# A change to a kernel

A Trainium2 kernel in Tile for eight cores. Each change is traced through the code before it is run; then its result is given, and at the end why.

## The inputs

From the reference program:

~~~python
D_MODEL = 2048
BATCH = 1
SEQ = 256
DEPTH = 1
CHUNK = 64
LEFT_CHUNKS = 8
BAND = (LEFT_CHUNKS + 1) * CHUNK
MEM_LEN = 256
A_HEADS = 16
A_HEAD_DIM = 64
A_WIDTH = A_HEADS * A_HEAD_DIM
MAX_REL = 128
B_HEADS = 16
QK_NOPE = 128
QK_ROPE = 64
V_HEAD = 128
Q_LORA = 512
KV_LORA = 512
ROPE_THETA = 10000.0
B_WIDTH = B_HEADS * V_HEAD
Q_BLOCK = 128
X_HEADS = 4
X_HEAD_DIM = D_MODEL // X_HEADS
D_FF = 5504
N_BRANCH = 2
IN_SPLITS = (A_WIDTH, 2 * A_WIDTH, 3 * A_WIDTH, 3 * A_WIDTH + Q_LORA,
             3 * A_WIDTH + Q_LORA + KV_LORA + QK_ROPE)
IN_COLS = 3 * A_WIDTH + Q_LORA + KV_LORA + QK_ROPE + N_BRANCH * D_MODEL
ALPHA = (2.0 * DEPTH) ** 0.25
BETA = (8.0 * DEPTH) ** -0.25
LN_EPS = 1e-5
RMS_EPS = 1e-6
NEG_INF = -1e30
kernel_name = 'hybrid_chunked_mla_macaron_deepnorm'
~~~

The reference program's inputs, by name, type and shape, before any split over the cores:

~~~text
x: bfloat16 [1, 256, 2048]
mem: bfloat16 [1, 256, 2048]
ffn1_w_in: bfloat16 [1, 2048, 11008]
ffn1_w_out: bfloat16 [1, 5504, 2048]
ln_ffn1_g: bfloat16 [1, 2048]
ln_ffn1_b: bfloat16 [1, 2048]
w_in: bfloat16 [1, 2048, 8256]
gate_bias: bfloat16 [1, 4096]
rel_bias: bfloat16 [1, 16, 257]
q_a_norm: bfloat16 [1, 512]
w_q_b: bfloat16 [1, 512, 3072]
kv_a_norm: bfloat16 [1, 512]
w_kv_b: bfloat16 [1, 512, 4096]
w_o_a: bfloat16 [1, 1024, 2048]
w_o_b: bfloat16 [1, 2048, 2048]
w_out: bfloat16 [1, 2048, 2048]
ln_mix_g: bfloat16 [1, 2048]
ln_mix_b: bfloat16 [1, 2048]
mem_ln_g: bfloat16 [1, 2048]
mem_ln_b: bfloat16 [1, 2048]
w_xq: bfloat16 [1, 2048, 2048]
w_xkv: bfloat16 [1, 2048, 4096]
w_xo: bfloat16 [1, 2048, 2048]
ln_x_g: bfloat16 [1, 2048]
ln_x_b: bfloat16 [1, 2048]
ffn2_w_in: bfloat16 [1, 2048, 11008]
ffn2_w_out: bfloat16 [1, 5504, 2048]
ln_ffn2_g: bfloat16 [1, 2048]
ln_ffn2_b: bfloat16 [1, 2048]
~~~

## The kernel

This version passes the check below. Parts that the changes do not touch are left out, as marked.

~~~python
import numpy as np
import concourse.bass as bass
from concourse import mybir
BF = mybir.dt.bfloat16
F32 = mybir.dt.float32
F16 = mybir.dt.float16
I32 = mybir.dt.int32
ACT = mybir.ActivationFunctionType
ALU = mybir.AluOpType
AX = mybir.AxisListType
GROUPS = [list(range(8))]
ALL = ("core_a", "core_b", "hbm")
PAIRS = ("core_a", "core_b")
ALPHA = float(2.0 ** 0.25)
NEG = -1e30
D = 2048
def input_shard_spec():
    return {
        "ffn1_w_out": (None, ALL, None),
        "ffn2_w_out": (None, ALL, None),
        "rel_bias": (None, ALL, None),
        "w_q_b": (None, None, ALL),
# ... lines 23 to 30 left out
def _tables():
    inv = 1.0 / (10000.0 ** (np.arange(0, 64, 2, dtype=np.float32) / 64))
    ang = np.arange(256, dtype=np.float32)[:, None] * inv[None, :]
    cos, sin = np.cos(ang), np.sin(ang)
    rope = np.concatenate([cos, cos, -sin, sin], axis=1).astype(np.float32)
    p = np.arange(128)
    ident = np.eye(128, dtype=np.float32)
    flip = ident[::-1].copy()
    blk = (p[:, None] % 16 == p[None, :] % 16).astype(np.float32) / D
    return rope, np.concatenate([ident, flip, blk], axis=1)
def kernel(tc, ins, outs):
# ... lines 42 to 48 left out
    window = []
    done = {}
    now = [0.0]
    dclk = [1.0]
    def arrive(key):
        done[key] = dclk[0] + 2.0
    def ld(dst, src):
        inst = sp.dma_start(out=dst, in_=src)
        size = float(np.prod(dst.shape)) * (2 if dst.shape[-1] >= 256 or dst.shape[-1] == 48 else 3.66)
        limit, total = (3.2e6 if len(window) < 24 else 1.15e6), size
        for earlier, amount in reversed(window):
            total += amount
            if total > limit:
                tc.add_manual_dep(
                    inst.ins,
                    earlier.ins.name,
                    mybir.DependencyInfo(mybir.DependencyClass.Sync, mybir.DependencyReason.DATA),
                    reason="load window",
                )
                break
        window.append((inst, size))
        dclk[0] = max(dclk[0], now[0]) + size / 330e3
        return inst
    with (
# ... lines 73 to 76 left out
        tc.sbuf_pool(name="tmp1", bufs=1) as t1p,
        tc.psum_pool(name="acc", bufs=6) as pacc,
        tc.psum_pool(name="tps", bufs=2) as ptp,
        tc.tile_pool(name="dr", bufs=1, space=bass.MemoryType.DRAM) as drp,
    ):
        rs_rx = [rx.tile([128, 8, 258], F16, name=f"rs_rx{h}") for h in range(2)]
        h_all = [rx.tile([128, 8, 16, 16], F16, name=f"h_all{h}") for h in range(2)]
        lat_all = rs_rx
        o_all = [rx.tile([128, 8, 384], F16, name=f"o_all{h}") for h in range(2)]
        m_all = rx.tile([128, 8, 512], F16, name="m_all")
        f_rx = [m_all[:].rearrange("p a b -> p (a b)")[:, bass.ts(h, D)] for h in range(2)]
        h_lo = [o_all[h][:, :, 0:256] for h in range(2)]
        shared = [t[:] for t in (*rs_rx, *h_all, *o_all, m_all)]
        const_f = cp.tile([128, 384], F32, name="const_f")
        act.dma_start(out=const_f[:], in_=const_d[:, :])
        ident = cp.tile([128, 128], BF, name="ident")
        flip = cp.tile([128, 128], BF, name="flip")
        dve.tensor_copy(ident[:], const_f[:, 0:128])
        identh = cp.tile([128, 128], F16, name="identh")
# ... lines 96 to 99 left out
        xh = wp.tile([128, 2, D], BF, name="xh", tag="s8a")
        w1 = ins["ffn1_w_in"][0].rearrange("(k p) n -> p k n", p=128)
        w2 = ins["ffn2_w_in"][0].rearrange("(k p) n -> p k n", p=128)
        def ffn_in_tile(name, c, w, step=4):
            t = wp.tile([128, 4, 1392], BF, name=f"{name}{c}", tag=f"fi{c}")
            for kk in range(0, 4, step):
                ts = slice(kk, kk + step)
                ks = slice(4 * c + kk, 4 * c + kk + step)
                ld(t[:, ts, 0:704], w[:, ks, bass.ds(pid * 688, 704)])
                ld(t[:, ts, 704:752], w[:, ks, bass.ds(pid * 688 + 6144, 48)])
                ld(t[:, ts, 752:1392], w[:, ks, bass.ds(pid * 688 + 5504, 640)])
            return t
        def small(dst, src):
            dclk[0] += 0.25
            sp.dma_start(out=dst, in_=src)
        own_x = cp.tile([128, 2, 256], BF, name="own_x")
        own_m = cp.tile([128, 2, 256], BF, name="own_m")
        ln_gb = {}
        def load_gb(nm):
            t = cp.tile([128, 2, 256], BF, name=f"gb_{nm}")
            for i, c in enumerate(("g", "b")):
                v = ins[f"{nm}_{c}"][0]
                small(t[:, i, :], bass.AP(v.tensor, v.offset, [[256, 8], [0, 16], [1, 256]]))
            ln_gb[nm] = t
        gain_d = drp.tile([1024], BF, name="gain_d")
        lgb = cp.tile([128, 1], BF, name="lgb")
        lg = cp.tile([128, 1], F32, name="lg")
        gbias = cp.tile([128, 4], BF, name="gbias")
        gbh = cp.tile([128, 4], F32, name="gbh")
        ext = drp.tile([2, 384], BF, name="ext")
        rel = ins["rel_bias"][0]
        rel_s = cp.tile([2, 384], BF, name="rel_s")
        rel_f = cp.tile([2, 1], F32, name="rel_f")
        hank = cp.tile([128, 2, 2, 128], BF, name="hank")
        rope_t = cp.tile([128, 2, 128], F32, name="rope_t")
        def small0():
            for g in range(2):
                small(own_m[:, g, :], ins["mem"][0][bass.ts(g, 16), :].rearrange("t (c f) -> c t f", c=8))
            load_gb("mem_ln")
            arrive("small")
        def small1():
            small(rel_s[:, 0:257], rel[:, :])
            small(gain_d[0:512], ins["q_a_norm"][0])
            small(gain_d[512:1024], ins["kv_a_norm"][0])
            for i in range(2):
                small(
                    gbias[:, 2 * i : 2 * i + 2],
                    ins["gate_bias"][0][bass.ds(pid * 256 + 2048 * i, 256)].rearrange("(m p) -> p m", p=128),
                )
        def small2():
            for h in range(2):
                small(
                    own_x[:, h, :],
                    x[bass.ds(pid * 16 + 128 * h, 16), :].rearrange("t (c f) -> c t f", c=8),
                )
            small(lgb[:], gain_d[bass.ds(pid * 128, 128)].rearrange("(p o) -> p o", o=1))
            load_gb("ln_ffn1")
            dve.tensor_copy(lg[:], lgb[:])
            dve.tensor_scalar(gbh[:], gbias[:], 0.5, None, ALU.mult)
            dve.tensor_copy(rel_f[:], rel_s[:, 256:257])
            dve.tensor_scalar(rel_s[:, 257:384], rel_s[:, 129:256], 0.0, rel_f[:, 0:1], ALU.mult, ALU.add)
        def small3():
            small(ext[:], rel_s[:])
            load_gb("ln_mix")
        def small4():
            small(rope_t[:], rope_d[:, :].rearrange("(h p) f -> p h f", p=128))
            load_gb("ln_x")
            for hd in range(2):
                for far in range(2):
                    e = ext[hd : hd + 1, 0:128]
                    small(hank[:, hd, far, :], bass.AP(e.tensor, e.offset + 1 + 128 * far, [[1, 128], [1, 128]]))
            load_gb("ln_ffn2")
        w1i = []
        for c in range(4):
            for h in range(2):
                ld(xh[:, h, bass.ts(c, 512)], x[bass.ts(h, 128), bass.ts(c, 512)])
            w1i.append(ffn_in_tile("f1i", c, w1, 4 if c in (1, 2) else 2))
            arrive(f"w1i{c}")
            (small0, small1, small2, small3)[c]()
        def up_slice(m):
            return slice(752 + 128 * m, 880 + 128 * m)
        fo_rem = cp.tile([128, D], BF, name="fo_rem")
        pool_e.memset(fo_rem[:], 0.0)
        def ffn_out_tiles(name):
            w = ins[name][0]
            tiles = []
            ld(fo_rem[0:48, :], w[640:688, :])
            for k in range(5):
                t = wp.tile([128, D], BF, name=f"{name}{k}", tag=f"fo{k}")
                ld(t[:], w[bass.ts(k, 128), :])
                tiles.append(t)
            return tiles + [fo_rem]
# ... lines 192 to 194 left out
        maskh = cp.tile([128, 128], BF, name="maskh")
        pool_e.memset(maskh[:], 0.0)
        pool_e.memset(maskh[0:64, 0:64], NEG)
        ones = cp.tile([128, 1], F32, name="ones")
        pool_e.memset(ones[:], 1.0)
        kaz, qaT, vaz, kpz, zg = [], [], [], [], []
        for h in range(2):
            t = cp.tile([128, 2, 128], F16, name=f"kaz{h}")
            pool_e.memset(t[:], 0.0)
            kaz.append(t)
            t = cp.tile([128, 2, 128], F16, name=f"vaz{h}")
            pool_e.memset(t[:], 0.0)
            vaz.append(t)
            qaT.append(cp.tile([128, 128], F16, name=f"qaT{h}"))
            kpz.append(cp.tile([128, 2, 128], F16, name=f"kpz{h}"))
            zg.append(cp.tile([128, 4, 128], F16, name=f"zg{h}"))
        def newton_rsqrt16(v, n, tag):
            y = tp.tile([128, n], F32, name="nw_y", tag=f"nw_y{tag}")
            dve.tensor_scalar(y[:].bitcast(I32), v.bitcast(I32), -0.5, 1597463007.0, ALU.mult, ALU.add)
            for off in (-3.0, -12.0):
                a = tp.tile([128, n], F32, name="nw_a", tag=f"nw_a{tag}")
                if n == 1:
                    dve.scalar_tensor_tensor(a[:], y[:], v, y[:], ALU.mult, ALU.mult)
                else:
                    dve.tensor_tensor(a[:], y[:], y[:], ALU.mult)
                    dve.tensor_tensor(a[:], a[:], v, ALU.mult)
                y2 = tp.tile([128, n], F32, name="nw_y", tag=f"nw_y{tag}")
# ... lines 222 to 224 left out
        def scale_gain(nm):
            g = ln_gb[nm][:, 0, :]
            act.activation(g, g, ACT.Copy, scale=0.0625)
        def ln_core(tag, t, st, gb, dst, lo=None):
            junk = t1p.tile([128, 256], BF, name="ln_junk")
            act.activation(junk[:], t, ACT.Square, accum_out=st[:, 1:2])
            yield 0, 2.4, 0
            ps = ptp.tile([128, 2], F32, name="ln_ps", tag="tp")
            pe.matmul(ps[:], blk, st[:], start=True, stop=True)
            mv = t1p.tile([128, 2], F32, name="ln_mv", tag=f"ln_mv{tag}")
            dve.tensor_copy(mv[:], ps[:])
            nv = t1p.tile([128, 1], F32, name="ln_nv", tag=f"ln_nv{tag}")
            dve.scalar_tensor_tensor(nv[:], mv[:, 0:1], mv[:, 0:1], mv[:, 1:2], ALU.mult, ALU.subtract)
            v = t1p.tile([128, 1], F32, name="ln_v", tag=f"ln_v{tag}")
            dve.tensor_scalar(v[:], nv[:], -1.0, 1e-5, ALU.mult, ALU.add)
            u = t1p.tile([128, 256], F32, name="ln_u", tag=f"ln_u{tag}")
# ... lines 241 to 244 left out
            if lo is None:
                dve.scalar_tensor_tensor(dst, u[:], y[:], gb[:, 1, :], ALU.mult, ALU.add)
            else:
                dve.scalar_tensor_tensor(u[:], u[:], y[:], gb[:, 1, :], ALU.mult, ALU.add)
                dve.tensor_copy(dst, u[:])
                dve.tensor_tensor(lo, u[:], dst, ALU.subtract)
            yield 0, 0.6 if lo is None else 1.2, 0
            return u
        def transpose_rows(dst, src):
            ps = ptp.tile([128, 2, 128], F16, name="tr_ps", tag="tp")
            for s in range(2):
                pe.transpose(ps[:, s, :], src[:, bass.ts(s, 128)], identh[:])
            for s in range(2):
                dve.tensor_copy(
                    dst.rearrange("f t (c s) -> f s c t", s=2)[:, s],
                    ps[:, s, :].rearrange("f (c t) -> f c t", t=16),
                )
# ... lines 262 to 265 left out
        ):
            sems = list(cc.sems)
            def gather(dst, src, pat="R p f -> S p R f", **sizes):
                sem = sems.pop()
                inc = cc.remote_dma_broadcast_einops(dst, src, remote_sem=sem, repeat=pat, **(dict(sizes=sizes) if sizes else {}))
                cc.wait_inc(sem, inc, acquire=[dst])
                return sent(np.prod(src.shape) / 32768)
            def scatter(dst, src):
                sem = sems.pop()
                inc = cc.remote_dma_broadcast_einops(
                    dst, src, remote_sem=sem,
                    rearrange="R (S p) (c f) -> S (c p) R f", sizes=dict(p=16, c=8),
                )
                cc.wait_inc(sem, inc, acquire=[dst])
                return sent(1.0)
            def sent(size):
                wait = min(max(dclk[0] - now[0], 0.0), 2.0)
                dclk[0] = max(dclk[0], now[0]) + 1.46 * size
                return 0.9 + 0.5 * wait + 1.46 * size
            tasks = []
            def spawn(gen, rank=1):
                tasks.append([rank, now[0], gen, None])
            def run():
                while tasks:
                    live = []
                    for i, (rank, ready, _, need) in enumerate(tasks):
                        if need is not None:
                            if need not in done:
                                continue
                            ready = max(ready, done[need])
                        live.append((max(ready, now[0]), rank, i))
                    assert live, [t[3] for t in tasks]
                    when, _, i = min(live)
                    now[0] = when
                    task = tasks[i]
                    try:
# ... lines 302 to 305 left out
                    if isinstance(got, str):
                        task[3] = got
                    else:
                        now[0] += got[0]
                        task[0], task[1], task[3] = got[2], now[0] + got[1], None
            def hlo(hf, k):
                return h_lo[hf].rearrange("p r (t k) -> p r t k", k=16)[:, :, :, k]
            def hk(hf, k):
                return h_all[hf][:].rearrange("p r t k -> p (r t) k")[:, :, k]
            KO = (5, 0, 1, 2, 3, 4)
            KF = (*range(8, 16), *range(8))
            resid = [cp.tile([128, 256], F32, name=f"resid{h}") for h in range(2)]
            def swiglu(dst, g_ps, u_ps, rows, n):
                th = tp.tile([128, n], F16, name="sw_th", tag="sw_th")
                act.activation(th[0:rows, :], g_ps, ACT.Tanh, scale=0.5)
                s = tp.tile([128, n], F32, name="sw_s", tag="sw_s")
                dve.scalar_tensor_tensor(s[0:rows, :], th[0:rows, :], 1.0, g_ps, ALU.add, ALU.mult)
                dve.tensor_tensor(dst, s[0:rows, :], u_ps, ALU.mult)
            aT = cp.tile([128, 6, 256], F16, name="aT")
            pool_e.memset(aT[:, 5, :], 0.0)
            def row_out(hf, lhs, wts, rank):
                part = tp.tile([128, D], F16, name="part")
                n = len(lhs)
                for c in range(4):
                    ps = pacc.tile([128, 512], F32, name="ro_ps", tag="acc")
                    for k in range(n):
                        pe.matmul(ps[:], lhs[k], wts[k][:, bass.ts(c, 512)], start=(k == 0), stop=(k == n - 1))
                    act.copy(part[:, bass.ts(c, 512)], ps[:])
                    yield n * 0.263, 0, rank
                yield 0, scatter(rs_rx[hf][:, :, 0:256], part[:]), 0
            def row_out_early(hf, lhs, wts):
                part = tp.tile([128, D], F16, name="part")
                pss = [pacc.tile([128, 512], F32, name="ro_ps", tag="acc") for _ in range(4)]
                n = len(lhs)
                for k in range(n):
                    for c in range(4):
                        pe.matmul(pss[c][:], lhs[k], wts[k][:, bass.ts(c, 512)], start=(k == 0), stop=(k == n - 1))
                    yield 1.05, 0, 0.9
                for c in range(4):
                    if c % 2:
                        dve.tensor_copy(part[:, bass.ts(c, 512)], pss[c][:])
                    else:
                        act.copy(part[:, bass.ts(c, 512)], pss[c][:])
                yield 0, scatter(rs_rx[hf][:, :, 0:256], part[:]) + 0.6, 0
            def ln_stage(hf, scale, gb, last=False, split=False):
                rs = rs_rx[hf][:, :, 0:256]
                s1 = t1p.tile([128, 4, 256], F16, name="s1")
                dve.tensor_tensor(s1[:], rs[:, 0:4, :], rs[:, 4:8, :], ALU.add)
                s2 = t1p.tile([128, 2, 256], F16, name="s2")
                dve.tensor_tensor(s2[:], s1[:, 0:2, :], s1[:, 2:4, :], ALU.add)
                s3 = t1p.tile([128, 256], F16, name="s3")
                dve.tensor_tensor(s3[:], s2[:, 0, :], s2[:, 1, :], ALU.add)
                t = t1p.tile([128, 256], F32, name="ln_t", tag=f"ln_t{hf}")
                st = tp.tile([128, 2], F32, name="ln_st")
                dve.scalar_tensor_tensor(t[:], s3[:], scale, resid[hf][:], ALU.mult, ALU.add, accum_out=st[:, 0:1])
                hb = t1p.tile([128, 256], BF if last else F16, name="ln_hb", tag=f"ln_hb{hf}")
                lo = tp.tile([128, 256], F16, name="ln_lo") if split else None
                xn = yield from ln_core(hf, t[:], st, gb, hb[:], lo[:] if split else None)
                if last:
                    gather(f_rx[hf], hb[:].bitcast(F16), "R (c p) f -> S (R p) (c f)", c=8)
                    return
                hT = tp.tile([128, 16, 16], F16, name="ln_hT")
                transpose_rows(hT[:], hb[:])
                lat = gather(h_all[hf][:].rearrange("p r t k -> p r (t k)"), hT[:].rearrange("p t k -> p (t k)"))
                r = resid[hf]
                if split:
                    lT = tp.tile([128, 16, 16], F16, name="ln_lT")
                    transpose_rows(lT[:], lo[:])
                    gather(h_lo[hf], lT[:].rearrange("p t k -> p (t k)"))
                    act.activation(r[:], xn[:], ACT.Copy, scale=ALPHA)
                else:
                    act.activation(r[:], hb[:], ACT.Copy, scale=ALPHA)
                done.setdefault(f"ln1_{hf}", now[0])
                yield 0.2, lat + 0.2, 0.9 + 0.1 * hf
            mT = cp.tile([128, 2, 16, 16], F16, name="mT")
            kxT = cp.tile([128, 4, 256], F16, name="kxT")
            vx = cp.tile([128, 2, 256], F16, name="vx")
            m_v = m_all[:].rearrange("p r (t k) -> p (r t) k", k=16)
            def mem_norm():
                yield "small"
                scale_gain("mem_ln")
                for g in range(2):
                    t = t1p.tile([128, 256], F32, name="ln_t", tag="ln_t0")
                    st = tp.tile([128, 2], F32, name="ln_st")
                    act.activation(t[:], own_m[:, g, :], ACT.Copy, accum_out=st[:, 0:1])
                    hb = t1p.tile([128, 256], F16, name="ln_hb", tag="ln_hb0")
                    yield from ln_core(0, t[:], st, ln_gb["mem_ln"], hb[:])
                    transpose_rows(mT[:, g], hb[:])
                for h in range(2):
                    act.activation(resid[h][:], own_x[:, h, :], ACT.Copy, scale=ALPHA)
                yield "oa0"
                lat = gather(m_all[:], mT[:].rearrange("p g t k -> p (g t k)"))
                yield 0, lat, 3.5
                done["mem"] = now[0]
            def mem_kv():
                yield "mem"
                yield "wv"
                for g in range(2):
                    ps = pacc.tile([128, 256], F32, name="vx_ps", tag="acc")
                    for k in range(16):
                        pe.matmul(ps[:], m_v[:, bass.ts(g, 128), k], W["wv"][:, k, :], start=(k == 0), stop=(k == 15))
                        if k % 4 == 3:
                            yield 0.53, 0, 1.25
                    act.copy(vx[:, g, :], ps[:])
                done["vx"] = now[0]
                yield "wk"
                for m in range(4):
                    ps = pacc.tile([128, 256], F32, name="kx_ps", tag="acc")
                    for k in range(16):
                        pe.matmul(ps[:], W["wk"][k // 8][:, k % 8, bass.ts(m, 128)], m_v[:, :, k], start=(k == 0), stop=(k == 15))
                        if k % 4 == 3:
                            yield 0.53, 0, 1.25
                    act.copy(kxT[:, m, :], ps[:])
                done["kx"] = now[0]
            xT = wp.tile([128, 16, 256], BF, name="xT", tag="s8b")
            wi = ins["w_in"][0].rearrange("(k p) n -> p k n", p=128)
            W = {}
            def ffn1():
                accs = [pacc.tile([128, 2, 256], F32, name=f"f1_{m}", tag="acc") for m in range(6)]
                def turn(c):
                    ps = ptp.tile([128, 4, 256], BF, name="xt_ps", tag="tp")
                    for kk in range(4):
                        for h in range(2):
                            pe.transpose(ps[:, kk, bass.ts(h, 128)], xh[:, h, bass.ts(4 * c + kk, 128)], ident[:])
                    act.copy(xT[:, 4 * c : 4 * c + 2, :], ps[:, 0:2])
                    dve.tensor_copy(xT[:, 4 * c + 2 : 4 * c + 4, :], ps[:, 2:4])
                turn(0)
                for c in range(4):
                    w = w1i[c]
                    yield f"w1i{c}"
                    def mm(kk, m):
                        k = 4 * c + kk
                        st, sp_ = (k == 0), (k == 15)
                        if m < 5:
                            pe.matmul(accs[m][:, 0, :], w[:, kk, bass.ts(m, 128)], xT[:, k, :], start=st, stop=sp_, skip_group_check=True)
                            pe.matmul(accs[m][:, 1, :], w[:, kk, up_slice(m)], xT[:, k, :], start=False, stop=sp_, skip_group_check=True)
                        else:
                            pe.matmul(accs[m][0:112, 0, :], w[:, kk, 640:752], xT[:, k, :], start=st, stop=sp_)
                    if c < 3:
# ... lines 445 to 450 left out
                        if c == 2:
                            load_vlk()
                            small4()
                            load_qk()
                    else:
                        for kk in range(2):
                            for m in range(6):
                                mm(kk, m)
                            yield 1.45, 0, 1
                        for m in (5, 0, 1, 2, 3, 4):
                            for kk in range(2, 4):
                                mm(kk, m)
                            if m < 5:
                                swiglu(aT[:, m, :], accs[m][:, 0, :], accs[m][:, 1, :], 128, 256)
                            else:
                                swiglu(aT[0:48, 5, :], accs[5][0:48, 0, :], accs[5][64:112, 0, :], 48, 256)
                            yield 0.53, 0, 1
                done["f1in"] = now[0]
                spawn(half(0), 1)
                spawn(half(1), 2)
            def load_wv():
                W["wv"] = wv = wp.tile([128, 16, 256], BF, name="wv", tag="s8a")
                for q in range(2):
                    ld(wv[:, bass.ts(q, 8), :], xkv[:, bass.ts(q, 8), bass.ds(pid * 256 + 2048, 256)])
                arrive("wv")
            def load_vlk():
                W["vlk"] = w_vlk = wp.tile([128, 16, 320], BF, name="w_vlk", tag="fi0")
                for q in range(2):
                    ks = bass.ts(q, 8)
                    ld(w_vlk[:, ks, 0:128], wi[:, ks, bass.ds(pid * 128 + 3072, 128)])
                arrive("lat")
                for q in range(2):
                    ks = bass.ts(q, 8)
                    ld(w_vlk[:, ks, 128:192], wi[:, ks, 4096:4160])
                    ld(w_vlk[:, ks, 192:320], wi[:, ks, bass.ds(pid * 128 + 2048, 128)])
                arrive("vlk")
            def load_qk():
                W["qk"] = w_qk = wp.tile([128, 16, 256], BF, name="w_qk", tag="fi1")
                for i in range(2):
                    for q in range(2):
                        ks = bass.ts(q, 8)
                        ld(w_qk[:, ks, bass.ts(i, 128)], wi[:, ks, bass.ds(pid * 128 + 1024 * i, 128)])
                arrive("qk")
            def load_gate(i):
                t = wp.tile([128, 16, 256], BF, name=f"wg{i}", tag=f"fi{2 + i}")
                for q in range(2):
                    ks = bass.ts(q, 8)
                    ld(t[:, ks, :], wi[:, ks, bass.ds(pid * 256 + 4160 + 2048 * i, 256)])
                W.setdefault("wg", []).append(t)
                arrive(f"wg{i}")
            def load_rest():
                yield "row1_1"
                W["wkvb"] = wkvb = wp.tile([128, 4, 512], BF, name="wkvb", tag="fo1")
                ld(wkvb[:], ins["w_kv_b"][0].rearrange("(k p) n -> p k n", p=128))
                W["wqb"] = wqb = wp.tile([128, 4, 384], BF, name="wqb", tag="fo2")
                ld(wqb[:], ins["w_q_b"][0].rearrange("(k p) n -> p k n", p=128))
                arrive("wb")
                load_gate(0)
                load_gate(1)
                W["woa"] = woa = wp.tile([128, 8, 256], BF, name="woa", tag="fo0")
                ld(woa[:], ins["w_o_a"][0].rearrange("(k p) n -> p k n", p=128))
                W["wob"] = []
                for q in range(2):
                    t = wp.tile([128, 8, 256], BF, name=f"wob{q}", tag=f"fo{3 + q}")
                    W["wob"].append(t)
                    ld(t[:], ins["w_o_b"][0].rearrange("(k p) n -> p k n", p=128)[:, bass.ts(q, 8), :])
                load_wv()
                W["wout"] = wout = wp.tile([128, 2, D], BF, name="wout", tag="s8b")
                for q in range(2):
                    ld(wout[:, q, :], ins["w_out"][0].rearrange("(k p) n -> p k n", p=128)[:, q, :])
                arrive("wo")
                W["wk"] = []
                for h, key in enumerate(("vlk1", "qk1")):
                    yield key
                    t = wp.tile([128, 8, 512], BF, name=f"wk{h}", tag=f"fi{h}")
                    for q in range(2):
                        ks = slice(8 * h + 4 * q, 8 * h + 4 * q + 4)
                        ld(t[:, bass.ts(q, 4), :], xkv[:, ks, bass.ds((pid // 2) * 512, 512)])
                    W["wk"].append(t)
                arrive("wk")
                W["wxq"] = wxq = wp.tile([128, 16, 512], BF, name="wxq", tag="s16")
                for q in range(4):
                    ld(wxq[:, bass.ts(q, 4), :], ins["w_xq"][0].rearrange("(k p) n -> p k n", p=128)[:, bass.ts(q, 4), :])
                arrive("wxq")
                W["w2i"] = [None] * 4
                for c, key in ((2, "g1"), (3, "g1"), (0, "kx"), (1, "kx")):
                    if c == 0:
                        yield "vx"
                        W["wxo"] = wxo = wp.tile([128, 2, D], BF, name="wxo", tag="s8a")
                        for q in range(2):
                            ld(wxo[:, q, :], ins["w_xo"][0].rearrange("(k p) n -> p k n", p=128)[:, q, :])
                        arrive("wxo")
                    yield key
                    W["w2i"][c] = ffn_in_tile("f2i", c, w2, 2)
                    arrive(f"w2i{c}")
                yield "y1"
                W["w2o"] = ffn_out_tiles("ffn2_w_out")
                arrive("w2o")
            def rope(dst, src, hf, heads):
                tab = rope_t[:, hf, :]
                t1 = t1p.tile([128, heads, 64], F32, name="rp1")
                t2 = t1p.tile([128, heads, 64], F32, name="rp2")
                for i in range(heads):
                    s = src[:, bass.ts(i, 64)]
                    dve.tensor_tensor(t1[:, i, :], s, tab[:, 0:64], ALU.mult)
                    dve.tensor_tensor(t2[:, i, 0:32], s[:, 32:64], tab[:, 64:96], ALU.mult)
                    dve.tensor_tensor(t2[:, i, 32:64], s[:, 0:32], tab[:, 96:128], ALU.mult)
                dve.tensor_tensor(dst, t1[:].rearrange("p a b -> p (a b)"), t2[:].rearrange("p a b -> p (a b)"), ALU.add)
            def mixer_proj(hf):
                yield "lat"
                w_vlk = W["vlk"]
                lps = pacc.tile([128, 128], F32, name="lat_ps", tag="acc")
# ... lines 563 to 568 left out
                lat = tp.tile([128, 258], F16, name="lat")
                sq = t1p.tile([128, 128], F32, name="sq")
                act.activation(sq[:], lps[:], ACT.Square)
                dve.tensor_scalar(lat[:, 0:128], lps[:], lg[:], None, ALU.mult)
                dve.scalar_tensor_tensor(lat[:, 128:256], lps[:], lg[:], lat[:, 0:128], ALU.mult, ALU.subtract)
                spawn(proj_rest(hf), 1 + 0.1 * hf)
                yield 0, 0.6, 0
                sps = ptp.tile([128, 1], F32, name="ss_ps", tag="tp")
                pe.matmul(sps[:], sq[:], ones[:], start=True, stop=True)
                dve.tensor_copy(lat[:, 256:257].bitcast(BF), sps[:])
                dve.tensor_tensor(lat[:, 257:258].bitcast(BF), sps[:], lat[:, 256:257].bitcast(BF), ALU.subtract)
                yield 0.3, gather(lat_all[hf][:], lat[:]), 0
            def proj_rest(hf):
                yield "qk"
                yield "vlk"
                w_vlk, w_qk = W["vlk"], W["qk"]
                ps = pacc.tile([128, 2, 128], F32, name="qk_ps", tag="acc")
                for i in range(2):
                    for k in range(16):
                        pe.matmul(ps[:, i], w_qk[:, k, bass.ts(i, 128)], hk(hf, k), start=(k == 0), stop=(k == 15))
                    yield 1.06, 0, 1 + 0.1 * hf
                done[f"qk{hf}"] = now[0]
                act.activation(qaT[hf][:], ps[:, 0, :], ACT.Copy, scale=0.125)
                act.copy(kaz[hf][0:64, 0, :], ps[0:64, 1, :])
                act.copy(kaz[hf][64:128, 1, :], ps[64:128, 1, :])
                ps = pacc.tile([128, 192], F32, name="vlk_ps", tag="acc")
                for k in range(16):
                    pe.matmul(ps[:], hk(hf, k), w_vlk[:, k, 128:320], start=(k == 0), stop=(k == 15))
                    if k == 7:
                        yield 0.8, 0, 1 + 0.1 * hf
                yield 0.8, 0, 1 + 0.1 * hf
                done[f"vlk{hf}"] = now[0]
                for i in range(2):
                    act.copy(vaz[hf][:, i, bass.ts(i, 64)], ps[:, 64 + 64 * i : 128 + 64 * i])
                kp = tp.tile([128, 3, 64], F16, name="kp")
                dve.memset(kp[:, 1, :], 0.0)
                rope(kp[:, 0, :], ps[:, 0:64], hf, 1)
                dve.tensor_copy(kp[:, 2, :], kp[:, 0, :])
                spawn(gates(hf), 1.4 + 0.2 * hf)
                spawn(att_a(hf), 0)
                yield 0, 1.2, 0
                kps = ptp.tile([128, 2, 128], F16, name="kp_ps", tag="tp")
                kpf = kp[:].rearrange("p a b -> p (a b)")
                pe.transpose(kps[:, 0, :], kpf[:, 0:128], identh[:])
                pe.transpose(kps[:, 1, :], kpf[:, 64:192], identh[:])
                act.copy(kpz[hf][:], kps[:])
                done[f"kp{hf}"] = now[0]
            def gates(hf):
                yield "wg0"
                yield "wg1"
                ps = pacc.tile([128, 4, 128], F32, name="g_ps", tag="acc")
                for i in range(4):
                    for k in range(16):
                        pe.matmul(ps[:, i], W["wg"][i // 2][:, k, bass.ts(i % 2, 128)], hk(hf, k), start=(k == 0), stop=(k == 15))
                        if k == 7:
                            yield 0.53, 0, 1.4 + 0.2 * hf
                    yield 0.53, 0, 1.4 + 0.2 * hf
                for i in range(4):
                    act.activation(zg[hf][:, i, :], ps[:, i, :], ACT.Tanh, scale=0.5, bias=gbh[:, i : i + 1])
                done[f"g{hf}"] = now[0]
            oT = [tp.tile([128, 3, 128], F16, name="oT") for _ in range(2)]
            knT, vB = [None, None], [None, None]
            def softmax(s_ps, n, scale, tag):
                mx = t1p.tile([128, 1], F32, name="sm_mx", tag=f"sm_mx{tag}")
                dve.tensor_reduce(mx[:], s_ps, AX.X, ALU.max, negate=True)
                if scale is not None:
                    m2 = t1p.tile([128, 1], F32, name="sm_m2", tag=f"sm_m2{tag}")
                    dve.tensor_tensor(m2[:], mx[:], scale, ALU.mult)
                    mx = m2
                p = t1p.tile([128, n], F16, name="sm_p", tag=f"smp{tag}")
                sm = t1p.tile([128, 1], F32, name="sm_s", tag=f"sm_s{tag}")
                act.activation(p[:], s_ps, ACT.Exp, bias=mx[:], scale=1.0 if scale is None else scale, accum_out=sm[:])
                yield 0, 1.5, 0
                rs = t1p.tile([128, 1], F32, name="sm_r", tag=f"sm_r{tag}")
                dve.reciprocal(rs[:], sm[:])
                act.activation(p[:], p[:], ACT.Copy, scale=rs[:])
                yield 0, 0.8, 0
                return p
            def transpose_p(p, nb, tag):
                pT = t1p.tile([128, nb, 128], F16, name="pT", tag=f"pT{tag}")
                ps = ptp.tile([128, nb, 128], F16, name="pT_ps", tag="tp")
                for b in range(nb):
                    pe.transpose(ps[:, b, :], p[:, bass.ts(b, 128)], identh[:])
                dve.tensor_copy(pT[:], ps[:])
                yield 0.07 * nb, 0.5, 0
                return pT
            def a_head(hf, i, res):
                nb = hf + 1
                ps = pacc.tile([128, 128 * nb], F32, name="sa_ps", tag="acc")
# ... lines 658 to 663 left out
                yield 0.13 * nb, 0.2, 0
                p = yield from softmax(ps[:], 128 * nb, None, f"a{i}")
                res[i] = yield from transpose_p(p, nb, f"a{i}")
                done[f"ah{hf}{i}"] = now[0]
            def att_a(hf):
                nb = hf + 1
                pTs = [None, None]
                if hf:
                    yield "oa0"
                yield 0, 0.6, 0
                for i in range(2):
                    spawn(a_head(hf, i, pTs), 0)
                yield f"ah{hf}0"
                yield f"ah{hf}1"
                ps = pacc.tile([128, 128], F32, name="oa_ps", tag="acc")
                for i in range(2):
                    for b in range(nb):
                        pe.matmul(ps[:], vaz[b][:, i, :], pTs[i][:, b, :], start=(i == 0 and b == 0), stop=(i == 1 and b == nb - 1))
                act.copy(oT[hf][:, 0, :], ps[:])
                yield 0.13 * nb, 0.4, 0
                done[f"oa{hf}"] = now[0]
            def mla_proj(hf):
                yield "wb"
                wqb, wkvb = W["wqb"], W["wkvb"]
                la = lat_all[hf]
                v = t1p.tile([128, 2], F32, name="rms_v", tag=f"rms_v{hf}")
# ... lines 690 to 694 left out
                qs = t1p.tile([128, 1], F32, name="rms_qs", tag=f"rms_qs{hf}")
                dve.tensor_scalar(qs[:], y[:, 0:1], float(192 ** -0.5), None, ALU.mult)
                ps = pacc.tile([128, 512], F32, name="kv_ps", tag="acc")
# ... lines 698 to 704 left out
                kn = tp.tile([128, 2, 2, 128], F16, name="kn", tag="kq")
                dve.tensor_scalar(kn[:, 0], psv[:, :, 0, :], y[:, 1:2], None, ALU.mult)
                dve.scalar_tensor_tensor(kn[:, 1], psv[:, :, 0, :], y[:, 1:2], kn[:, 0], ALU.mult, ALU.subtract)
                vb = cp.tile([128, 2, 128], F16, name=f"vb{hf}")
                act.activation(vb[:], psv[:, :, 1, :], ACT.Copy, scale=y[:, 1:2])
                vB[hf] = vb
                qps = pacc.tile([128, 2, 128], F32, name="qn_ps", tag="acc")
# ... lines 712 to 718 left out
                pps = pacc.tile([128, 2, 64], F32, name="qp_ps", tag="acc")
# ... lines 720 to 726 left out
                qn = tp.tile([128, 2, 2, 128], F16, name="qn", tag="kq")
                act.copy(qn[:, 0], qps[:])
                kps = ptp.tile([128, 2, 2, 128], F16, name="kn_ps", tag="tp")
                for u in range(2):
                    for i in range(2):
                        pe.transpose(kps[:, u, i, :], kn[:, u, i, :], identh[:])
                kt = cp.tile([128, 2, 2, 128], F16, name=f"knT{hf}")
                act.copy(kt[:], kps[:])
                knT[hf] = kt
                qp = tp.tile([128, 128], F16, name="qp")
# ... lines 737 to 739 left out
                qps2 = ptp.tile([128, 128], F16, name="qpT_ps", tag="tp")
                pe.transpose(qps2[:], qp[:], identh[:])
                qpT = tp.tile([128, 128], F16, name="qpT")
                act.copy(qpT[:], qps2[:])
                yield 0.1, 0.4, 0
                done[f"kn{hf}"] = now[0]
                return qs, qn, qpT
            def b_head(hf, i, qs, qn, qpT):
                nb = hf + 1
                ps = pacc.tile([128, 128 * nb], F32, name="sb_ps", tag="acc")
# ... lines 750 to 756 left out
                yield 0.3 * nb, 0.2, 0
                p = yield from softmax(ps[:], 128 * nb, qs[:], f"b{i}")
                pT = yield from transpose_p(p, nb, f"b{i}")
                ops = pacc.tile([128, 128], F32, name="ob_ps", tag="acc")
                for b in range(nb):
                    pe.matmul(ops[:], vB[b][:, i, :], pT[:, b, :], start=(b == 0), stop=(b == nb - 1))
                act.copy(oT[hf][:, 1 + i, :], ops[:])
                yield 0.07 * nb, 0.4, 0
                done[f"bh{hf}{i}"] = now[0]
            def mixer_out(hf):
                yield "wo"
                woa, wob, wout = W["woa"], W["wob"], W["wout"]
                zT = tp.tile([128, 2, 128], F16, name="zT")
                za = t1p.tile([128, 2, 128], F32, name="za")
                for m in range(2):
                    ps = pacc.tile([128, 2, 128], F32, name="y_ps", tag="acc")
                    ms = bass.ts(m, 128)
                    for r in range(8):
                        pe.matmul(ps[:, 0, :], woa[:, r, ms], o_all[hf][:, r, 0:128], start=(r == 0), stop=(r == 7))
                    yield 0.53, 0, 1.2 + 0.1 * hf
                    for k in range(16):
                        j = 1 + k % 2
                        pe.matmul(ps[:, 1, :], wob[k // 8][:, k % 8, ms], o_all[hf][:, k // 2, bass.ts(j, 128)], start=(k == 0), stop=(k == 15))
                    yield 1.06, 0, 1.2 + 0.1 * hf
                    if m == 0:
                        yield f"g{hf}"
                    for i in range(2):
                        dve.scalar_tensor_tensor(za[:, i, :], zg[hf][:, 2 * i + m, :], 1.0, ps[:, i, :], ALU.add, ALU.mult)
                    dve.tensor_tensor(zT[:, m, :], za[:, 0, :], za[:, 1, :], ALU.add)
                done[f"y{hf}"] = now[0]
                yield 0, 0.7, 0
                yield from row_out(hf, [zT[:, k, :] for k in range(2)], [wout[:, k, :] for k in range(2)], 1.2 + 0.1 * hf)
            xscale = float(512 ** -0.5)
            def cross(hf):
                wxq = W["wxq"]
                ps = pacc.tile([128, 4, 128], F32, name="xq_ps", tag="acc")
                for m in range(4):
                    for k in range(16):
                        pe.matmul(ps[:, m], wxq[:, k, bass.ts(m, 128)], hk(hf, k), start=(k == 0), stop=(k == 15))
                    yield 1.06, 0, 1.22 + 0.1 * hf
                qx = tp.tile([128, 4, 128], F16, name="qx", tag="kq")
                act.activation(qx[:, 0:2], ps[:, 0:2], ACT.Copy, scale=xscale)
                dve.tensor_scalar(qx[:, 2:4], ps[:, 2:4], xscale, None, ALU.mult)
                yield 0, 0.5, 0
                yield "kx"
                ps = pacc.tile([128, 256], F32, name="sx_ps", tag="acc")
                for m in range(4):
                    pe.matmul(ps[:], qx[:, m, :], kxT[:, m, :], start=(m == 0), stop=(m == 3))
                yield 0.53, 0.1, 0
                p = yield from softmax(ps[:], 256, None, f"x{hf}")
                pT = yield from transpose_p(p, 2, f"x{hf}")
                ops = pacc.tile([128, 2, 128], F32, name="ox_ps", tag="acc")
                for m in range(2):
                    for b in range(2):
                        pe.matmul(ops[:, m, :], vx[:, b, bass.ts(m, 128)], pT[:, b, :], start=(b == 0), stop=(b == 1))
                ox = tp.tile([128, 2, 128], F16, name="ox")
                act.copy(ox[:, 0], ops[:, 0])
                dve.tensor_copy(ox[:, 1], ops[:, 1])
                yield 0.27, 0.4, 0
                yield "wxo"
                wxo = W["wxo"]
                yield from row_out(hf, [ox[:, k, :] for k in range(2)], [wxo[:, k, :] for k in range(2)], 1.22 + 0.1 * hf)
            def ffn2(hf):
                hs = bass.ts(hf, 128)
                yield "w2i1"
                w2i = W["w2i"]
                for m in (5, 0, 1, 2, 3, 4):
                    ps = pacc.tile([128, 2, 128], F32, name="f2_ps", tag="acc")
                    for k in KF:
                        w, kk = w2i[k // 4], k % 4
                        st, sp_ = (k == KF[0]), (k == KF[-1])
                        if m < 5:
                            pe.matmul(ps[:, 0], w[:, kk, bass.ts(m, 128)], hk(hf, k), start=st, stop=sp_)
                        else:
                            pe.matmul(ps[0:112, 0], w[:, kk, 640:752], hk(hf, k), start=st, stop=sp_)
                    yield 1.06, 0, 3 + 0.1 * hf
                    if m < 5:
# ... lines 834 to 836 left out
                        swiglu(aT[:, m, hs], ps[:, 0, :], ps[:, 1, :], 128, 128)
                    else:
                        swiglu(aT[0:48, 5, hs], ps[0:48, 0, :], ps[64:112, 0, :], 48, 128)
                yield 0, 0.9, 3 + 0.1 * hf
                yield "w2o"
                yield from row_out(hf, [aT[:, k, hs] for k in KO], [W["w2o"][k] for k in KO], 3 + 0.1 * hf)
            def half(hf):
                hs = bass.ts(hf, 128)
                if hf == 0:
                    scale_gain("ln_ffn1")
                    yield from row_out_early(hf, [aT[:, k, hs] for k in KO], [w1o[k] for k in KO])
                else:
                    yield from row_out(hf, [aT[:, k, hs] for k in KO], [w1o[k] for k in KO], 1.1)
                done[f"row1_{hf}"] = now[0]
                yield from ln_stage(hf, 0.25, ln_gb["ln_ffn1"], split=True)
                yield from mixer_proj(hf)
                qs, qn, qpT = yield from mla_proj(hf)
                yield f"kp{hf}"
                if hf:
                    yield "bh00"
                    yield "bh01"
                for i in range(2):
                    spawn(b_head(hf, i, qs, qn, qpT), 0)
                yield f"oa{hf}"
                yield f"bh{hf}0"
                yield f"bh{hf}1"
                yield 0, gather(o_all[hf][:], oT[hf][:].rearrange("p a b -> p (a b)")), 1.2 + 0.1 * hf
                if hf == 0:
                    for nm in ("ln_mix", "ln_x", "ln_ffn2"):
                        scale_gain(nm)
                yield from mixer_out(hf)
                yield from ln_stage(hf, 0.5, ln_gb["ln_mix"])
                yield "wxq"
                yield from cross(hf)
                yield from ln_stage(hf, 1.0, ln_gb["ln_x"])
                yield from ffn2(hf)
                yield from ln_stage(hf, 0.25, ln_gb["ln_ffn2"], last=True)
                for q in range(2):
                    eng = act if q and hf else sp
                    eng.dma_start(out=out[0, hs, bass.ts(q, 1024)].bitcast(F16), in_=f_rx[hf][:, bass.ts(q, 1024)])
            spawn(ffn1(), 1)
            spawn(mem_norm(), 0)
            spawn(mem_kv(), 5)
            spawn(load_rest(), 0)
            run()
~~~

## The check

Each version is built for the chip and then run in the instruction-level simulator with its race detector on. The run must end, and the outputs must be finite and agree with the reference within bounds. A version can fail by a data race, a semaphore race, a deadlock, NaN or inf, wrong values, a read of memory that it has not written, or a refusal by the build. The simulator fills memory that was never written with NaN and refuses most reads of bytes that still belong to an earlier tile. Tile gives a tile its slot at its first write; tiles of one tag take their slots in the order in which the code first writes them, while other ready work may be reordered; a deadlock over slots is found when the kernel is built. The race detector takes semaphore waits and drains, with what follows from them, as order. Queue order serves between TensorE's matmuls and transposes, except in the row-tile case below; on another engine it does not order a compute instruction's write after an earlier compute instruction's read, whatever the distance. It also counts as data races, when nothing orders them, two engines on one PSUM bank and 32-partition quadrant, reads included; two matmuls from different row tiles of one tiling mode into one bank and quadrant; and two Pool instructions in which different Q7 cores both read or both write the same 16 partitions, the cores being counted from each operand's start partition. A wait on an engine's compute instruction covers its earlier compute instructions. Most reads of SBUF or PSUM bytes last written under another tensor's name are refused, padding included.

## Change 1, to the kernel above

~~~diff
--- before.py
+++ after.py
@@ -331,8 +331,9 @@
                     for k in range(n):
                         pe.matmul(ps[:], lhs[k], wts[k][:, bass.ts(c, 512)], start=(k == 0), stop=(k == n - 1))
                     act.copy(part[:, bass.ts(c, 512)], ps[:])
-                    yield n * 0.263, 0, rank
-                yield 0, scatter(rs_rx[hf][:, :, 0:256], part[:]), 0
+                    if n > 2:
+                        yield n * 0.263, 0, rank
+                yield (0 if n > 2 else 4 * n * 0.263), scatter(rs_rx[hf][:, :, 0:256], part[:]), 0
             def row_out_early(hf, lhs, wts):
                 part = tp.tile([128, D], F16, name="part")
                 pss = [pacc.tile([128, 512], F32, name="ro_ps", tag="acc") for _ in range(4)]
@@ -395,10 +396,19 @@
                     act.activation(resid[h][:], own_x[:, h, :], ACT.Copy, scale=ALPHA)
                 yield "oa0"
                 lat = gather(m_all[:], mT[:].rearrange("p g t k -> p (g t k)"))
-                yield 0, lat, 3.5
+                yield 0, lat, 0
                 done["mem"] = now[0]
             def mem_kv():
                 yield "mem"
+                yield "wk"
+                for m in range(4):
+                    ps = pacc.tile([128, 256], F32, name="kx_ps", tag="acc")
+                    for k in range(16):
+                        pe.matmul(ps[:], W["wk"][k // 8][:, k % 8, bass.ts(m, 128)], m_v[:, :, k], start=(k == 0), stop=(k == 15))
+                        if k % 4 == 3:
+                            yield 0.53, 0, 1.25
+                    act.copy(kxT[:, m, :], ps[:])
+                done["kx"] = now[0]
                 yield "wv"
                 for g in range(2):
                     ps = pacc.tile([128, 256], F32, name="vx_ps", tag="acc")
@@ -408,15 +418,6 @@
                             yield 0.53, 0, 1.25
                     act.copy(vx[:, g, :], ps[:])
                 done["vx"] = now[0]
-                yield "wk"
-                for m in range(4):
-                    ps = pacc.tile([128, 256], F32, name="kx_ps", tag="acc")
-                    for k in range(16):
-                        pe.matmul(ps[:], W["wk"][k // 8][:, k % 8, bass.ts(m, 128)], m_v[:, :, k], start=(k == 0), stop=(k == 15))
-                        if k % 4 == 3:
-                            yield 0.53, 0, 1.25
-                    act.copy(kxT[:, m, :], ps[:])
-                done["kx"] = now[0]
             xT = wp.tile([128, 16, 256], BF, name="xT", tag="s8b")
             wi = ins["w_in"][0].rearrange("(k p) n -> p k n", p=128)
             W = {}
@@ -514,7 +515,6 @@
                     t = wp.tile([128, 8, 256], BF, name=f"wob{q}", tag=f"fo{3 + q}")
                     W["wob"].append(t)
                     ld(t[:], ins["w_o_b"][0].rearrange("(k p) n -> p k n", p=128)[:, bass.ts(q, 8), :])
-                load_wv()
                 W["wout"] = wout = wp.tile([128, 2, D], BF, name="wout", tag="s8b")
                 for q in range(2):
                     ld(wout[:, q, :], ins["w_out"][0].rearrange("(k p) n -> p k n", p=128)[:, q, :])
@@ -528,19 +528,19 @@
                         ld(t[:, bass.ts(q, 4), :], xkv[:, ks, bass.ds((pid // 2) * 512, 512)])
                     W["wk"].append(t)
                 arrive("wk")
+                load_wv()
                 W["wxq"] = wxq = wp.tile([128, 16, 512], BF, name="wxq", tag="s16")
                 for q in range(4):
                     ld(wxq[:, bass.ts(q, 4), :], ins["w_xq"][0].rearrange("(k p) n -> p k n", p=128)[:, bass.ts(q, 4), :])
                 arrive("wxq")
                 W["w2i"] = [None] * 4
-                for c, key in ((2, "g1"), (3, "g1"), (0, "kx"), (1, "kx")):
-                    if c == 0:
-                        yield "vx"
+                for c, key in ((2, "g1"), (3, "g1"), (0, "kx"), (1, "vx")):
+                    yield key
+                    if c == 1:
                         W["wxo"] = wxo = wp.tile([128, 2, D], BF, name="wxo", tag="s8a")
                         for q in range(2):
                             ld(wxo[:, q, :], ins["w_xo"][0].rearrange("(k p) n -> p k n", p=128)[:, q, :])
                         arrive("wxo")
-                    yield key
                     W["w2i"][c] = ffn_in_tile("f2i", c, w2, 2)
                     arrive(f"w2i{c}")
                 yield "y1"
@@ -604,7 +604,7 @@
                 dve.memset(kp[:, 1, :], 0.0)
                 rope(kp[:, 0, :], ps[:, 0:64], hf, 1)
                 dve.tensor_copy(kp[:, 2, :], kp[:, 0, :])
-                spawn(gates(hf), 1.4 + 0.2 * hf)
+                spawn(gates(hf), 1.19 + 0.015 * hf)
                 spawn(att_a(hf), 0)
                 yield 0, 1.2, 0
                 kps = ptp.tile([128, 2, 128], F16, name="kp_ps", tag="tp")
@@ -621,8 +621,8 @@
                     for k in range(16):
                         pe.matmul(ps[:, i], W["wg"][i // 2][:, k, bass.ts(i % 2, 128)], hk(hf, k), start=(k == 0), stop=(k == 15))
                         if k == 7:
-                            yield 0.53, 0, 1.4 + 0.2 * hf
-                    yield 0.53, 0, 1.4 + 0.2 * hf
+                            yield 0.53, 0, 1.19 + 0.015 * hf
+                    yield 0.53, 0, 1.19 + 0.015 * hf
                 for i in range(4):
                     act.activation(zg[hf][:, i, :], ps[:, i, :], ACT.Tanh, scale=0.5, bias=gbh[:, i : i + 1])
                 done[f"g{hf}"] = now[0]
@@ -773,11 +773,11 @@
                     ms = bass.ts(m, 128)
                     for r in range(8):
                         pe.matmul(ps[:, 0, :], woa[:, r, ms], o_all[hf][:, r, 0:128], start=(r == 0), stop=(r == 7))
-                    yield 0.53, 0, 1.2 + 0.1 * hf
+                    yield 0.53, 0, 1.2 + 0.01 * hf
                     for k in range(16):
                         j = 1 + k % 2
                         pe.matmul(ps[:, 1, :], wob[k // 8][:, k % 8, ms], o_all[hf][:, k // 2, bass.ts(j, 128)], start=(k == 0), stop=(k == 15))
-                    yield 1.06, 0, 1.2 + 0.1 * hf
+                    yield 1.06, 0, 1.2 + 0.01 * hf
                     if m == 0:
                         yield f"g{hf}"
                     for i in range(2):
@@ -785,7 +785,7 @@
                     dve.tensor_tensor(zT[:, m, :], za[:, 0, :], za[:, 1, :], ALU.add)
                 done[f"y{hf}"] = now[0]
                 yield 0, 0.7, 0
-                yield from row_out(hf, [zT[:, k, :] for k in range(2)], [wout[:, k, :] for k in range(2)], 1.2 + 0.1 * hf)
+                yield from row_out(hf, [zT[:, k, :] for k in range(2)], [wout[:, k, :] for k in range(2)], 1.2 + 0.01 * hf)
             xscale = float(512 ** -0.5)
             def cross(hf):
                 wxq = W["wxq"]
@@ -805,6 +805,7 @@
                 yield 0.53, 0.1, 0
                 p = yield from softmax(ps[:], 256, None, f"x{hf}")
                 pT = yield from transpose_p(p, 2, f"x{hf}")
+                yield "vx"
                 ops = pacc.tile([128, 2, 128], F32, name="ox_ps", tag="acc")
                 for m in range(2):
                     for b in range(2):
@@ -860,7 +861,7 @@
                 yield f"oa{hf}"
                 yield f"bh{hf}0"
                 yield f"bh{hf}1"
-                yield 0, gather(o_all[hf][:], oT[hf][:].rearrange("p a b -> p (a b)")), 1.2 + 0.1 * hf
+                yield 0, gather(o_all[hf][:], oT[hf][:].rearrange("p a b -> p (a b)")), 1.2 + 0.01 * hf
                 if hf == 0:
                     for nm in ("ln_mix", "ln_x", "ln_ffn2"):
                         scale_gain(nm)
~~~

### Trace

1. The hunks, in order.
- `row_out`: for n = 2 (`mixer_out`, `cross`) the four per-chunk yields go, and one cost is charged with the scatter. It touches `part`, tag `acc` and `rs_rx`.
- `mem_norm`: the last yield's rank goes from 3.5 to 0.
- `mem_kv`: the `kx` loop now precedes the `vx` loop. It touches `acc`, `kxT`, `vx`, `m_all`, `W["wk"]` and `W["wv"]`.
- `load_rest`: `load_wv()` (tag `s8a`) moves after the `wk` loads. `wxo` (`s8a`) moves between `f2i0` and `f2i1`, and chunk 1's key becomes `vx`.
- `gates`: ranks become 1.19 + 0.015·hf. `mixer_out` and the `o_all` yield: ranks become 1.2 + 0.01·hf.
- `cross`: `yield "vx"` is added before `ox_ps`.

2. `row_out`. For n = 6 the yields are as before and the final one costs 0. For n = 2, c = 0..3 each write a fresh `ro_ps` with two matmuls (start at k = 0, stop at k = 1), and `act.copy` drains it into columns 512c to 512c+511. After c = 3 all 2048 columns of `part` are written before `scatter(...)` reads it. The yield is a tuple `(2.104, latency, 0)`, the shape that `run` indexes as `got[0..2]`. Four consecutive `acc` tiles, each drained by its own copy, hold nothing across a yield, so slot pressure falls here.

3. Can the Python scheduler run dry and trip `assert live`? Follow the keys.
- `load_rest` waits for `row1_1`, then loads `wb`, the gates, `woa`, `wob` and `wout`, and sets `wo`.
- It then waits for `vlk1` and `qk1`, both set in `proj_rest(1)`. That task needs only `qk` and `vlk`, which `load_vlk` and `load_qk` set during `ffn1`.
- Then it sets `wk`, `wv` and `wxq` with no wait between them.
- Then `g1`: `gates(1)` needs `wg0` and `wg1`, already set.
- Then `kx` and `vx`: `mem_kv` needs `mem` (after `oa0`), `wk` and `wv`, all set earlier.
- Then `y1`: `mixer_out(1)` needs `wo` and `g1`.

No key of `mem_kv` waits on a later step of `load_rest`. `cross` needs `wxq`, `kx`, `vx` and `wxo`, and `wxo` comes after `vx`. `ffn2` needs `w2i1`, now the last chunk loaded, so `w2i` entries 2, 3, 0 and 1 are all filled by then. The key graph has no cycle.

4. Are the dictionary entries present when read? `W["wk"]` has both halves before `arrive("wk")`, and `mem_kv` indexes `[k // 8]` for k = 0..15 after `yield "wk"`. `W["wv"]` is set inside `load_wv` before `arrive("wv")`, and `yield "wv"` precedes its use. `W["wxo"]` precedes `arrive("wxo")`. All hold.

5. Slots of `s8a`. The first-write order is `xh`, `wv`, `wxo`, as before. `xh` is last read by `turn` in `ffn1`, long before `row1_1`. The last read of `wv` is in `vx` g = 1, k = 15, traced before `done["vx"]`. `wxo` is loaded only after key `vx`, so the reads it must follow are already traced.

6. Slots of `fi0` and `fi1`. The chains are `f1i0`, `w_vlk`, `wk0`, `f2i0` and `f1i1`, `w_qk`, `wk1`, `f2i1`. `f2i0` is loaded after `kx`, when every `wk` read (m = 0..3) is traced. `f2i1` is loaded after `vx`, which in the new `mem_kv` follows `kx`. The old code's key for chunk 1 was `kx`; the new one is stricter.

7. Could the SP load order lock? Its order is now ..., `wout`, `wk0`, `wk1`, `wv`, `wxq`, `f2i2`, `f2i3`, `f2i0`, `wxo`, `f2i1`, `w2o`. `f2i0` waits on the `kx` matmuls, which need `wk` (earlier in the list) and the memory gather. `wxo` waits on the `vx` matmuls, which need `wv` (earlier). The `add_manual_dep` edges in `ld` run from a load to one already in `window`, hence backwards only. No forward edge appears.

8. Is any tile read before it is written? `cross` reads `vx[:, b, ...]` in the `ox_ps` matmuls. Formerly `done["vx"]` preceded `done["kx"]`, so `yield "kx"` covered both; after the swap `kx` says nothing of `vx`. The added `yield "vx"` stands directly before those matmuls, and `done["vx"]` follows both `act.copy(vx[:, g, :], ps[:])`. `kxT` is still guarded by `yield "kx"`. Both reads are traced after their writers, and Tile derives the waits.

9. Does something held over the new `yield "vx"` block? Live there is `pT`, tagged `pTx0` or `pTx1`, one slot each and one user each in the text. `sx_ps` was consumed by the exp in `softmax`, and `ops` is created after the yield, so no `acc` slot is held.

10. `m_all` is overwritten at the end through `f_rx`, by other cores. Could a peer write while this core still reads `m_v`? Its ffn2 `ln_stage` gather needs this core's ffn2 scatter, which follows `ln_x`, which follows the `cross` scatter. That scatter depends on `ox`, computed from `pT` (all of `kxT`) and from both halves of `vx`. Every `m_v` read therefore precedes the remote write by data flow, on either order of the loops.

11. `h_all[hf]` is overwritten by the `ln_mix` gather, while `gates` reads `hk(hf, k)`. The rank changes move `gates` about, but `mixer_out` yields `g{hf}` and `zT` reads `zg`. The mixer scatter, and so any peer's next gather, still follows the gate matmuls.

12. Ranks and the single-slot `za`. Does `mixer_out(1)` come between the two m trips of `mixer_out(0)`? Once past `g0`, half 0 yields with zero delay at rank 1.2 against 1.21, so it wins each tie at equal time. Before `g0` it has not written `za`. `gates(0)` at 1.19 precedes the mixer, which shortens the time `y_ps` is held. The gap between 1.2 and 1.21 is smaller than before but has the same sign.

13. `acc` has six slots. Once `ffn1` is done, tasks that hold one or more over yields are the two halves, the two gates, `mem_kv`, and briefly `a_head`, `b_head` or `proj_rest`. With `mem_kv` at 1.25, a held `kx_ps` can sit while others run, giving roughly five with two short heads on top. If the count touches seven, the oldest tile's remaining matmuls read only loaded weights and gathered data, but a slot cycle is possible if PE's order puts them behind the seventh tile's first matmul. The bodies of `a_head`, `b_head` and `mla_proj` are partly left out, so the exact peak cannot be formed; what is printed shows no cycle.

14. `kq` in `tp` has hidden depth. `qx` is held over `yield "kx"`, as before, and `kx` no longer waits for `vx`. What releases `qx` is the score matmul, which needs only `kxT`. Nothing on that path allocates from `kq`.

15. Semaphores: each gather or scatter still pops its own, and the number of calls is unchanged. The trace depends on no core-specific value (`pid` enters only addresses), so all cores pair the same pops.

16. Weighing. No operand, shape or arithmetic changes. The riskiest new access is the read of `vx` in `cross`, since `kx` ceased to imply it; it is closed by `yield "vx"` and `done["vx"] = now[0]`. The residual risk is a slot cycle in `acc` or a `tp` tag under the new interleaving, which would show as a deadlock in the build. The forecast is a pass.

Verdict before the run: it passes the check (chance of passing: 88 in 100).

### Result

The version passed the check.

## Why change 1 passed

A near version read memory that it had not written, or went out of bounds:

~~~text
concourse.bass_interp.WorkerFailure: Worker process crashed during simulation: 2 (exit code 1), 3 (exit code 1), 4 (exit code 1), 5 (exit code 1), 6 (exit code 1), 7 (exit code 1), 8 (exit code 1)
Worker 2 raised RuntimeError: Attempt to read data for sbuf tensor vx_244 (id: 58) accessed memory that's uninitialized
(The other workers' errors are in this exception's `raised`, and on stderr.)
~~~

From that version to this one:

~~~diff
--- before.py
+++ after.py
@@ -397,5 +397,5 @@
                 yield "oa0"
                 lat = gather(m_all[:], mT[:].rearrange("p g t k -> p (g t k)"))
-                yield 0, lat, 3.5
+                yield 0, lat, 0
                 done["mem"] = now[0]
             def mem_kv():
@@ -806,4 +806,5 @@
                 p = yield from softmax(ps[:], 256, None, f"x{hf}")
                 pT = yield from transpose_p(p, 2, f"x{hf}")
+                yield "vx"
                 ops = pacc.tile([128, 2, 128], F32, name="ox_ps", tag="acc")
                 for m in range(2):
~~~

The change reverses `mem_kv`, so `done["kx"]` is now set before the `vx` loop. In the kernel above, `cross` read `vx[:, b, bass.ts(m, 128)]` behind `yield "kx"` alone, and that sufficed because `done["vx"]` came earlier in the same task. After the swap `kx` says nothing about `vx`. The new `yield "vx"` in `cross`, directly before `ops`, restores the order: `done["vx"] = now[0]` follows both `act.copy(vx[:, g, :], ps[:])`, so the writes are traced before the matmuls that read them, and Tile makes the reads wait.

The near version lacks that line and stopped with a read of `vx_244` that is "uninitialized". The message names the buffer but not the reading instruction; the only printed reader of `vx` is that `ox_ps` matmul. The near version also keeps rank 3.5 in `mem_norm`. That value changes when `done["mem"]` is set among competing tasks, so it likely made `mem_kv` later; which of the two lines alone would have sufficed is not run. Rank states only a preference, whereas the `yield` excludes the bad order.

The deciding rule comes from the code: a key orders a reader only behind what was traced before that key was set. The refusal of the unwritten read comes from the message.

On a chip. No chip run of this version is shown, and a pass in the simulator leaves that open.

The trace in hindsight. The forecast was right. Step 8 decided it: `kx` ceased to cover `vx`, and `yield "vx"` closes the gap. Step 9 holds: `pTx0` and `pTx1` come from `t1p` with `bufs=1`, and each is written once, by its own half. Step 2 is false in "slot pressure falls here": the old `row_out` also traced each `act.copy` before its yield, so it held no `ro_ps` across a yield either. Step 6 is false in "the new one is stricter": in each version chunk 1's key is the last that `mem_kv` sets, so it covers both loops. Neither slip bears on the result. Step 13 rested on left-out bodies (`a_head`, `b_head`, `mla_proj`) and formed no peak for `acc`; step 14 said `tp` depth is hidden. The pass settles the doubt about a slot deadlock in step 16.

To carry over. When two producers in one generator task change places, check each reader that waited only on the key set last, and see that it now waits on the key of every buffer it reads.
